# A change to a kernel

A Trainium2 kernel in raw Bass. Each change is traced through the code before it is run; then its result is given, and at the end why.

## The inputs

From the reference program:

~~~python
D_MODEL = 1024
BATCH = 1
SEQ = 1024
DEPTH = 2
DEC_BATCH = 1
DEC_SEQ = 64
PAST_LEN = 256
CHUNK = 64
HEAD_DIM = 64
D_MIX = D_MODEL
RMS_EPS = 1e-6
NEG_INF = -1e30
N_EVEN = (DEPTH + 1) // 2
N_ODD = DEPTH // 2
H_A = (D_MIX // 2) // HEAD_DIM
KVH_A = 2
G_A = H_A // KVH_A
WINDOW = 128
A_LEFT = WINDOW // CHUNK
A_KEEP = min(WINDOW, PAST_LEN)
T5_BUCKETS = 32
T5_MAX_DIST = 128
C_B = D_MIX // 2
H_B = C_B // HEAD_DIM
DECAY_LORA = 64
ICLR_LORA = 64
VRES_LORA = 32
GATE_LORA = 128
LNX_EPS = 64e-5
B_SPLITS = (C_B, DECAY_LORA, C_B, C_B, ICLR_LORA, GATE_LORA)
B_PROJ = sum(B_SPLITS)
H_C = (D_MIX // 2) // HEAD_DIM
C_LEFT = 8
C_KEEP = min(C_LEFT * CHUNK, PAST_LEN)
REL_CLIP = 128
C_D = D_MIX // 2
CONV_W = 31
LN_EPS = 1e-5
D_FF = -(-8 * D_MODEL // (3 * 256)) * 256
E_SPLITS = (H_A * HEAD_DIM, KVH_A * HEAD_DIM, KVH_A * HEAD_DIM, B_PROJ)
O_SPLITS = (H_C * HEAD_DIM, H_C * HEAD_DIM, H_C * HEAD_DIM, 2 * C_D)
E_IN = sum(E_SPLITS)
O_IN = sum(O_SPLITS)
~~~

The reference program's inputs, by name, type and shape:

~~~text
x_prompt: float32 [1, 1024, 1024]
x_sample: float32 [1, 64, 1024]
cache_a_k: float32 [1, 1, 128, 2, 64]
cache_a_v: float32 [1, 1, 128, 2, 64]
state_b_wkv: float32 [1, 1, 8, 64, 64]
state_b_shift: float32 [1, 1, 1792]
cache_c_k: float32 [1, 1, 256, 8, 64]
cache_c_v: float32 [1, 1, 256, 8, 64]
state_d_conv: float32 [1, 1, 30, 512]
norm_mix_g: float32 [2, 1024]
norm_ffn_g: float32 [2, 1024]
norm_final_g: float32 [1024]
t5_table: float32 [32, 8]
w_in_e: float32 [1, 1024, 2560]
w_out_e: float32 [1, 1024, 1024]
a_sink: float32 [1, 8]
b_mu: float32 [1, 1792]
b_w0: float32 [1, 512]
b_w2: float32 [1, 64, 512]
b_a0: float32 [1, 512]
b_a2: float32 [1, 64, 512]
b_g2: float32 [1, 128, 512]
b_kk: float32 [1, 512]
b_ka: float32 [1, 512]
b_rk: float32 [1, 8, 64]
b_lnx_w: float32 [1, 512]
b_lnx_b: float32 [1, 512]
b_v0: float32 [0, 512]
b_v1: float32 [0, 512, 32]
b_v2: float32 [0, 32, 512]
w_in_o: float32 [1, 1024, 2560]
w_out_o: float32 [1, 1024, 1024]
c_rel_table: float32 [1, 8, 257]
d_dw_w: float32 [1, 31, 512]
d_dw_b: float32 [1, 512]
d_ln_g: float32 [1, 512]
d_ln_b: float32 [1, 512]
ffn_w_gate: float32 [2, 1024, 2816]
ffn_w_up: float32 [2, 1024, 2816]
ffn_w_down: float32 [2, 2816, 1024]
~~~

## The kernel

This version passes the check below. Parts that the changes do not touch are left out, as marked.

~~~python
from contextlib import ExitStack
import numpy as np
import concourse.bass as bass
from concourse import mybir
F32 = mybir.dt.float32
F32R = mybir.dt.float32r
ACT = mybir.ActivationFunctionType
ALU = mybir.AluOpType
AX = mybir.AxisListType.X
ds = bass.ds
P = 128
D = 1024
# ... lines 13 to 29 left out
WP = W1 - DEC + P
BLOCKS = 9
WAVE = 3
LEVELS = 6
# ... lines 34 to 43 left out
ZW = UW - (TAPS - 1)
VEC_A, VEC_C = 384, 768
def repeat(eng, start, end, body):
    if end - start <= 1:
        for i in range(start, end):
            body(i)
    else:
        with eng.Fori(start, end) as i:
            body(i)
class Chain:
# ... lines 54 to 63 left out
    def loop(self, start, end, per, body):
        if end - start <= 1:
            for i in range(start, end):
                body(i)
            return
        first = self.n
        with self.eng.Fori(start, end) as i:
            self.extra = (i - start) * per
            body(i)
        assert self.n - first == per, (self.n - first, per)
        self.extra = 0
        self.n = first + per * (end - start)
def trunk(nc, d):
    ctx = ExitStack()
    with ctx:
# ... lines 79 to 113 left out
        def whole(t):
            return t[tuple(slice(None) for _ in t.shape)]
# ... lines 116 to 119 left out
        ident = const("ident", [P, P])
# ... lines 121 to 124 left out
        level_mask = const("level_mask", [P, LEVELS - 1, P])
# ... lines 126 to 138 left out
        at_rt = const("at_rt", [P, 2, WP])
# ... lines 140 to 142 left out
        v_cur = const("v_cur", [P, WP])
# ... lines 144 to 146 left out
        xx = at("xx", [P, 2, 2, WAVE, P], pair0)
        y_sb = at("y_sb", [P, 2, WAVE, P], pair0 + 6144)
        sa = const("sa", [P, 2, WAVE, 4, P])
        y_mid = at("y_mid", [P, W1], cursor[0] - 4 * 2 * WAVE * 4 * P)
        y_var = at("y_var", [P, W1], cursor[0] - 4 * 2 * WAVE * 4 * P + 4 * W1)
        bt_level = const("bt_level", [P, 2, WAVE, P])
        tm = const("tm", [P, WAVE, 4, P])
# ... lines 154 to 159 left out
        bk_hat = const("bk_hat", [P, 2, WAVE * P])
# ... lines 161 to 165 left out
        x0_mask = const("x0_mask", [P, 2, P])
# ... lines 167 to 184 left out
        ln_t = at("ln_t", [P, 4, NT], H0)
        ln_r = at("ln_r", [P, NT], H0 + 4 * tok)
        cursor[0] = hid0
        pick_a = const("pick_a", [P, VEC_A])
        pick_c = const("pick_c", [P, 3, VEC_C])
        table_a = const("table_a", [P, 8])
        table_c = const("table_c", [P, 3, 8])
        vec_sb = const("vec_sb", [P, 2, VEC_C])
        PS = ctx.enter_context(nc.psum_tensor("PS", [P, 8, 512], F32))
        x_home = nc.dram_tensor("x_home", (P, KT, NT), F32, kind="Internal").ap()
        vec_home = nc.dram_tensor("vec_home", (2, 8, VEC_C), F32, kind="Internal")
        names = """first_sums gains_loaded consts_loaded w_loaded0 w_loaded1 w_hi_ready w_lo_ready product_done evac_done
            h_hi_ready h_lo_ready sq_done sum_done stat_done stat_read ms_ready rstd_ready gate_ready
            u_ready hid_ready hid_hi_ready hid_lo_ready dve_chain act_chain pool_chain barrier stored x_saved y_ready
# ... lines 199 to 205 stand in the diff
            p_ready pt_done pt_ev pv_done o_ev sk_ready conv_done z_ready zc_pool_ready
            conv_staged cstate_loaded lnm_done lnc_ready lnv_done lnr_ready lnq_ready lnz_ready silu_ready""".split()
        sm = {n: sem(n) for n in names}
        w_loaded = [sm["w_loaded0"], sm["w_loaded1"]]
        x_loaded = [sem(f"x_loaded{g}") for g in range(NG)]
        stages = [("w_e", 20, KT, 0), ("w_oe", 8, KT, 0)]
        for k0, kn in FFN_GROUPS:
            stages += [("w_gu0", 2 * kn, KT, 2 * k0), ("w_d0", 8, kn, k0)]
        stages += [("w_o", 20, KT, 0), ("w_oo", 8, KT, 0)]
        for k0, kn in FFN_GROUPS:
            stages += [("w_gu1", 2 * kn, KT, 2 * k0), ("w_d1", 8, kn, k0)]
        bases = list(np.cumsum([0] + [s[1] for s in stages]))
        tiles_k = [s[2] for s in stages for _ in range(s[1])]
        n_tiles = int(bases[-1])
# ... lines 220 to 229 left out
        def pe_tile(pe, n, slot, kn, hi, lo, before=None):
# ... lines 231 to 245 left out
        def pe_stage(pe, s, hi, lo, before=None, norm=None, between=None):
# ... lines 247 to 249 left out
            if between:
                between()
# ... lines 252 to 275 left out
        def sp_tile(sp, s, slot, i):
# ... lines 277 to 280 left out
            src = d[name][i + first, :, :, :] if not name.startswith("w_d") else d[name][i, :, first:first + kn, :]
            sp.dma_start(w_raw[slot][:, 0:kn, :], src).then_inc(w_loaded[slot], 16)
# ... lines 283 to 291 left out
        def act_hi(act, j, slot, base, kn):
# ... lines 293 to 295 left out
            act.activation(w_hi[slot][:, 0:kn, :], w_raw[slot][:, 0:kn, :], ACT.Copy).then_inc(sm["w_hi_ready"], 1)
# ... lines 297 to 336 left out
        def act_h(act, norm, h, order):
            for i, g in order:
                c0, cn = GROUPS[g]
                wait_x(act, norm, i, g)
                act.activation(h_hi[:, ds(i, 1), c0:c0 + cn], x[:, ds(i, 1), c0:c0 + cn], ACT.Copy,
# ... lines 342 to 355 left out
        def pool_sq(pool, norm, i, count=1):
            for g, (c0, cn) in enumerate(GROUPS):
# ... lines 358 to 363 left out
                pool.tensor_tensor(sumsq[:, c0:c0 + cn], sumsq[:, c0:c0 + cn], sq_t[:, g, 0:cn],
                                   ALU.add).then_inc(sm["sum_done"], count)
        POOL_SQ = 3
        def dve_first_squares(dve, chain):
            for g, (c0, cn) in enumerate(GROUPS):
                dve.tensor_tensor(rstd[:, c0:c0 + cn], x[:, POOL_SQ, c0:c0 + cn], x[:, POOL_SQ, c0:c0 + cn], ALU.mult)
                n = []
                for i in range(POOL_SQ + 1, KT):
# ... lines 372 to 376 left out
                    n.append(chain.step(dve.tensor_tensor(rstd[:, c0:c0 + cn], rstd[:, c0:c0 + cn], t, ALU.add)))
                chain.wait(n[-1])
            dve.tensor_copy(up_t[:, 0, 0:1], rstd[:, 0:1]).then_inc(sm["first_sums"], 1)
        def dve_rstd(dve, norm):
            for g, (c0, cn) in enumerate(GROUPS):
                n = norm * NG + g
                dve.wait_ge(sm["stat_done"], n + 1)
                dve.tensor_scalar(rstd[:, c0:c0 + cn], PS[:, 6 + n % 2, 0:cn], 1.0 / D, RMS_EPS,
                                  ALU.mult, ALU.add).then_inc(sm["stat_read"], 1)
# ... lines 386 to 408 left out
        def dve_in_even(dve, chain):
# ... lines 410 to 424 left out
            chain(dve.tensor_copy(pb[:, :, 1 + SEQ:2 + SEQ], shift_in[:, :].unsqueeze(2)))
            dve.tensor_copy(shift_out[:, 0, :].unsqueeze(2), pb[:, :, SEQ:SEQ + 1])
            chain(dve.tensor_copy(shift_out[:, 1, :].unsqueeze(2), pb[:, :, PBW - 1:PBW]))
            shifted = []
            for i in range(6):
                for g, (c0, cn) in enumerate(GROUPS):
                    dve_scaled(dve, i + (bases[0] + NPB), i % 2, g, akvq[:, i, c0:c0 + cn])
                for t in range(NPB * i // 6, NPB * (i + 1) // 6):
# ... lines 433 to 435 left out
                    ins = dve.scalar_tensor_tensor(pb[:, t, 1:PBW], shift_t[:, t % 2, :], mu[:, t:t + 1],
                                                   pb[:, t, 1:PBW], ALU.mult, ALU.add)
# ... lines 438 to 504 left out
        def act_hidden(act, s, layer, k0, kn):
            gate = act_gate(act, ACT.Silu, bases[s])
            def work(j, slot):
# ... lines 508 to 510 left out
                for g, (c0, cn) in enumerate(GROUPS):
                    act.wait_ge(sm["hid_ready"], j * NG + (NG * (layer * FT + k0) + g + 1))
                    act.activation(hid_hi[:, ds(j, 1), c0:c0 + cn], hid_t[:, g % 2, 0:cn], ACT.Copy)\
# ... lines 514 to 525 left out
        def dve_residual(dve, s, after=None):
            def pair(j):
                for slot in range(2):
                    i = 2 * j + slot
                    for g, (c0, cn) in enumerate(GROUPS):
                        dve.wait_ge(sm["product_done"], i * NG + (bases[s] * NG + g + 1))
                        dve.tensor_tensor(x[:, ds(i, 1), c0:c0 + cn], PS[:, NG * slot + g, 0:cn],
                                          x[:, ds(i, 1), c0:c0 + cn], ALU.add).then_inc(sm["evac_done"], 1)
# ... lines 534 to 545 left out
        def act_concat(act, layer):
            for i, g in by_group:
                for (a, b), src in concat_source(layer, i, g):
                    ins = act.activation(h_hi[:, i, a:b], src, ACT.Copy)
                ins.then_inc(sm["h_hi_ready"], 1)
        def dve_concat(dve, layer, first):
            for n, (i, g) in enumerate(by_group):
                dve.wait_ge(sm["h_hi_ready"], first + n + 1)
                for (a, b), src in concat_source(layer, i, g):
                    ins = dve.tensor_tensor(h_lo[:, i, a:b], src, h_hi[:, i, a:b].bitcast(F32), ALU.subtract)
                ins.then_inc(sm["h_lo_ready"], 1)
        def block_cols(b):
            return b * P if b < BLOCKS - 1 else W1 - DEC
# ... lines 559 to 562 left out
        halves = [slice(0, HD), slice(HD, P)]
        def over_pairs(loop, between, waves):
            between(0, None)
            def pair(m):
                waves(m)
                between(m + 1, m)
            loop(0, PAIRS - 1, pair)
            waves(PAIRS - 1)
            between(None, PAIRS - 1)
        def rwkv_act(act):
            act.activation(pb[0:HD, 12, 1:PBW], pb[0:HD, 12, 1:PBW], ACT.Tanh).then_inc(sm["squashed"], 1)
            act.activation(pb[:, 13, 1:PBW], pb[:, 13, 1:PBW], ACT.Sigmoid).then_inc(sm["squashed"], 1)
            def between(p, f):
                if p is not None:
# ... lines 577 to 579 left out
                    act.wait_ge(sm["low_done"], 2 * p + 2)
                    act.activation(thirds(at_rt[:, 0, 0:W1]), PS[:, 0:3, 0:G3], ACT.Sigmoid, bias=rc[:, 0:1])\
                       .then_inc(sm["sg_ready"], 1)
                    act.wait_ge(sm["cum_ready"], p + 1)
                    act.activation(at_rt[:, 1, 0:W1], kt_[:, 0:W1], ACT.Exp, scale=-DECAY).then_inc(sm["exp_ready"], 1)
                    act.activation(pinv[:, 0:W1], kt_[:, 0:W1], ACT.Exp, scale=DECAY).then_inc(sm["exp_ready"], 1)
                    act.activation(at_rt[:, 0, 0:W1], at_rt[:, 0, 0:W1], ACT.Exp, scale=-DECAY)\
                       .then_inc(sm["exp_ready"], 1)
                if f is not None:
                    act.wait_ge(sm["var_read"], f + 1)
                    act.activation(y_var[:, :], y_var[:, :], ACT.Ln).then_inc(sm["log_ready"], 1)
                    act.wait_ge(sm["log_ready"], (p if p is not None else PAIRS) + f + 1)
                    act.activation(y_var[:, :], y_var[:, :], ACT.Exp, scale=-0.5).then_inc(sm["vroot_ready"], 1)
                if p is not None:
                    act.wait_ge(sm["ss_read"], p + 1)
# ... lines 595 to 607 stand in the diff
                    for l in range(LEVELS - 1):
                        for h in range(2):
                            act.wait_ge(sm["y_done"], 10 * q + (2 * l + h + 1))
                            act.activation(y_sb[:, h, :, :].rearrange("p b c -> p (b c)"),
                                           PS[:, h, 0:WAVE * P], ACT.Copy).then_inc(sm["ysb_ready"], 1)
                    act.wait_ge(sm["mh_done"], q + 1)
                    for h, r in enumerate(halves):
                        for p in range(2):
# ... lines 616 to 621 stand in the diff
                    ins.then_inc(sm["y_stored"], 1)
            over_pairs(lambda start, end, body: repeat(act, start, end, body), between, waves)
        def rwkv_pool(pool, chain):
            pool.wait_ge(sm["rw_loaded"], 64)
            pool.wait_ge(sm["gated"], 1)
            def between(p, f):
                if p is None:
                    return
                if f is not None:
                    pool.wait_ge(sm["tm_done"], 9 * p)
                pool.tensor_copy(v_cur[:, 0:W1], pb[:, ds(p + 4, 1), 1:PBW].rearrange("p a c -> p (a c)"))\
                    .then_inc(sm["r_staged"], 1)
                pool.tensor_copy(wa2_cur[:, :], wa2[:, ds(p * P, P)]).then_inc(sm["r_staged"], 1)
                pool.tensor_copy(rc[:, :], rw_par[:, ds(p, 1), :].rearrange("p a c -> p (a c)"))\
                    .then_inc(sm["r_staged"], 1)
                pool.wait_ge(sm["r_staged"], 3 * p + 3)
                pool.wait_ge(sm["gated"], p + 1)
                pool.tensor_tensor(rc_end[:, :], rc[:, :], ones[:, 0:9], ALU.mult).then_inc(sm["end_staged"], 1)
                pool.tensor_copy(g2_cur[:, :], g2[:, ds(p * P, P)]).then_inc(sm["end_staged"], 1)
# ... lines 641 to 657 stand in the diff
                                       .broadcast_to([P, 2 * WAVE, P]), ALU.mult).then_inc(sm["mdiag_ready"], 1)
                    for l in range(1, LEVELS - 1):
                        for h in range(2):
                            pool.wait_ge(sm["y_done"], 10 * q + (2 * (l - 1) + h + 1))
# ... lines 662 to 668 stand in the diff
                for g in range(3):
                    last = pe.matmul(PS[:, bank + g, 0:G3], lhs, rhs[rows, g * G3:(g + 1) * G3],
                                     start=True, stop=True)
                return last
            def between(p, f):
                low = pb[:, 12, 1:PBW]
                if f is not None:
                    pe.wait_ge(sm["y_stored"], 3 * f + 4)
                    spread(head_ones[:, :], slice(0, P), at_rt[:, 1, 0:W1], 0).then_inc(sm["mean_done"], 1)
                    pe.wait_ge(sm["s_new"], 17 * f + 17)
                if p is not None:
                    pe.wait_ge(sm["r_staged"], 3 * p + 3)
                    spread(wa2_cur[HD:P, :], halves[1], low, 3).then_inc(sm["low_done"], 1)
                if f is not None:
                    pe.wait_ge(sm["yc_ready"], f + 1)
# ... lines 684 to 686 left out
                if f is not None:
                    spread(head_ones[:, :], slice(0, P), y_var, 3).then_inc(sm["var_done"], 1)
                if p is not None:
                    pe.wait_ge(sm["sg_ready"], 2 * p + 2)
                    pe.wait_ge(sm["ksq_ready"], p + 1)
                    spread(head_ones[:, :], slice(0, P), kt_, 0).then_inc(sm["ss_done"], 1)
                if f is not None:
                    pe.wait_ge(sm["end_staged"], 2 * f + 2)
                    pe.wait_ge(sm["var_read"], f + 1)
                    spread(g2_cur[:, :], slice(0, P), pb[:, 13, 1:PBW], 3).then_inc(sm["zg_done"], 1)
                if p is not None:
                    pe.wait_ge(sm["rk_ready"], p + 1)
                    pe.wait_ge(sm["ss_read"], p + 1)
                    spread(head_ones[:, :], slice(0, P), kk_, 0).then_inc(sm["bonus_done"], 1)
            def waves(m):
# ... lines 702 to 717 stand in the diff
                        pe.wait_ge(sm["sa_ready"], 6 * q + (u + 1))
                        pe.matmul(PS[:, 3 + u % 2, 0:2 * P], bt_[r, cols[b]], at_rt[r, :, cols[b]],
                                  start=True, stop=True)
                        pe.matmul(PS[:, 3 + u % 2, 2 * P:4 * P], kt_[r, cols[b]], at_rt[r, :, cols[b]],
                                  start=True, stop=True)
                        pe.matmul(PS[:, 5 + u % 2, 0:P], at_rt[r, 0, cols[b]], bt_[r, cols[b]],
                                  start=True, stop=True).then_inc(sm["ab_done"], 1)
                pe.wait_ge(sm["tm_ready"], 3 * q + 3)
                pe.wait_ge(sm["sa_ready"], 6 * q + 8)
                for h in range(2):
                    for b in range(WAVE):
                        u = 3 * h + b
                        last = pe.matmul(PS[:, 6, u * HD:(u + 1) * HD], sa[:, h, b, 2, :], tm[:, b, 3, halves[h]],
                                         start=True, stop=True)
# ... lines 732 to 740 stand in the diff
                            last = pe.matmul(PS[:, h, b * P:(b + 1) * P], bt_level[:, h, b, :], xx[:, h, 0, b, :],
                                             start=True, stop=True)
                        last.then_inc(sm["y_done"], 1)
                    for h in range(2):
                        pe.wait_ge(sm["ysb_ready"], 10 * q + (2 * l + h + 1))
                        for b in range(WAVE):
                            if l < LEVELS - 2:
                                pe.matmul(PS[:, 2 + 2 * h, b * P:(b + 1) * P], xx[:, h, 1, b, :], y_sb[:, h, b, :],
                                          start=True, stop=True)
                            last = pe.matmul(PS[:, 3 + 2 * h, b * P:(b + 1) * P], y_sb[:, h, b, :],
                                             xx[:, h, 1, b, :], start=True, stop=True)
                        last.then_inc(sm["xprod_done"], 1)
                pe.wait_ge(sm["akv_ready"], q + 1)
                for h in range(2):
                    pe.wait_ge(sm["xadd"], 10 * q + (8 + h + 1))
                    for b in range(WAVE):
                        pe.matmul(PS[:, h, b * P:b * P + HD], xx[:, h, 1, b, :], tm[:, b, 0, halves[h]],
                                  start=True, stop=True)
                        last = pe.matmul(PS[:, h, b * P + HD:(b + 1) * P], xx[:, h, 1, b, :], akv[:, h, b, :],
                                         start=True, stop=True)
                    last.then_inc(sm["wz_done"], 1)
                pe.wait_ge(sm["wz_ready"], 2 * q + 2)
                for h, r in enumerate(halves):
                    for b in range(WAVE):
                        last = pe.matmul(PS[r, 4, b * P:(b + 1) * P], wz[:, h, b, 0, :], sa[:, h, b, 1, :],
                                         start=True, stop=True)
                last.then_inc(sm["reff_done"], 1)
                for p, rows in enumerate(halves):
                    for h, r in enumerate(halves):
                        for b in range(WAVE):
                            pe.matmul(PS[r, 2 + p, b * P:b * P + HD], wz[rows, h, b, 0, :], tm[rows, b, 1, r],
                                      start=True, stop=True)
                            out = PS[r, 2 + p, b * P + HD:(b + 1) * P]
# ... lines 774 to 779 stand in the diff
                        pe.matmul(out, tm[:, b, 3, r], sa[:, h, b, 3, :], start=b == 0, stop=False,
                                  skip_group_check=True)
                        pe.matmul(out, wz[:, h, b, 1, :], sa[:, h, b, 1, :], start=False, stop=False,
                                  skip_group_check=True)
                steps = 2 * WAVE if w < 2 else 2 * WAVE - 1
                pe.wait_ge(sm["mbd_ready"], q + 1)
                pe.wait_ge(sm["s_init"], q + 1)
                for c in range(steps):
                    if c:
# ... lines 789 to 794 stand in the diff
                    for p in range(2):
                        last = pe.matmul(PS[:, 7, b * P + p * HD:b * P + (p + 1) * HD], s_bd[:, 2 * b + p, :],
                                         r_eff[:, b, halves[p]], start=False, stop=True, skip_group_check=True)
                last.then_inc(sm["yb_done"], 1)
            over_pairs(lambda start, end, body: repeat(pe, start, end, body), between, waves)
        def rwkv_dve(dve, chain):
            for t in (at_rt[:, :, W1:WP], kt_[:, W1:WP], bt_[:, W1:WP], bonus[:, W1:WP], v_cur[:, W1:WP],
                      decay_end[:, :], h_bd[:, :, :]):
                dve.memset(t, 0.0)
            dve.wait_ge(sm["rw_loaded"], 64)
            chain(dve.tensor_scalar(rw_par[:, :, 7:8], rw_par[:, :, 3:4], -1.0, 1.0, ALU.mult, ALU.add))
            dve.memset(s_bd[:, :, :], 0.0).then_inc(sm["gated"], 1)
            dve.memset(wz[:, :, :, :, :], 0.0).then_inc(sm["sa_ready"], 2)
            dve.memset(r_eff[:, :, :], 0.0).then_inc(sm["y_stored"], 1)
            def between(p, f):
                T0, T2, T1 = at_rt[:, 0, 0:W1], at_rt[:, 1, 0:W1], kt_[:, 0:W1]
# ... lines 811 to 815 left out
                if f is not None:
                    dve.wait_ge(sm["mean_done"], f + 1)
                    chain(dve.scalar_tensor_tensor(thirds(y_mid), PS[:, 0:3, 0:G3], -1.0 / HD, thirds(T2),
                                                   ALU.mult, ALU.add))
                    dve.tensor_tensor(y_var[:, :], y_mid[:, :], y_mid[:, :], ALU.mult).then_inc(sm["yc_ready"], 1)
                if p is not None:
                    dve.wait_ge(sm["sg_ready"], 2 * p + 2)
                    for c in range(SEQ // CHUNK + 1):
                        c0 = c * CHUNK if c < SEQ // CHUNK else W1 - DEC
                        n = chain.step(dve.tensor_tensor_scan(kt_[:, c0:c0 + CHUNK], ones[:, 0:CHUNK],
                                                              at_rt[:, 0, c0:c0 + CHUNK], 0.0, ALU.mult, ALU.add))
# ... lines 827 to 830 left out
                if f is not None:
                    dve.wait_ge(sm["var_done"], f + 1)
                    dve.tensor_scalar(thirds(y_var), PS[:, 3:6, 0:G3], 1.0 / HD, LNX_EPS, ALU.mult, ALU.add)\
# ... lines 834 to 841 left out
                if f is not None:
                    dve.wait_ge(sm["vroot_ready"], f + 1)
                    end = chain.step(dve.tensor_tensor(y_mid[:, :], y_mid[:, :], y_var[:, :], ALU.mult))
# ... lines 845 to 847 left out
                if f is not None:
                    dve.wait_ge(sm["end_staged"], 2 * f + 2)
                    chain.wait(end)
                    end = chain.step(dve.tensor_scalar(y_mid[:, :], y_mid[:, :], rc_end[:, 5:6], rc_end[:, 6:7],
                                                       ALU.mult, ALU.add))
# ... lines 853 to 856 left out
                if f is not None:
                    chain.wait(end)
                    end = chain.step(dve.tensor_tensor(y_mid[:, :], y_mid[:, :], tile(f + 4), ALU.add))
                if p is not None:
                    k_step = chain.step(dve.tensor_scalar(T1, T4, rc[:, 3:4], rc[:, 7:8], ALU.mult, ALU.add))
# ... lines 862 to 864 left out
                    k_step = chain.step(dve.tensor_tensor(T1, T1, tile(p), ALU.mult))
                if f is not None:
                    dve.wait_ge(sm["zg_done"], f + 1)
                    chain.wait(end)
                    dve.tensor_tensor(tile_thirds(f + 8), PS[:, 3:6, 0:G3], thirds(y_mid), ALU.mult)\
                       .then_inc(sm["gated"], 1)
                if p is not None:
                    chain.wait(k_step)
                    chain(dve.scalar_tensor_tensor(T5, tile(p + 8), rc[:, 4:5], T1, ALU.mult, ALU.mult))
                    dve.tensor_tensor(T1, T1, T3, ALU.mult).then_inc(sm["rk_ready"], 1)
                    nq = SEQ // CHUNK
                    dve.tensor_copy(decay_end[:, 0:nq].unsqueeze(2),
                                    at_rt[:, 1, 0:SEQ].rearrange("p (n c) -> p n c", c=CHUNK)[:, :, CHUNK - 1:CHUNK])
                    chain(dve.tensor_copy(decay_end[:, nq:nq + 1], at_rt[:, 1, W1 - 1:W1]))
                    chain(dve.tensor_tensor(T2, T2, tile(p + 8), ALU.mult))
# ... lines 880 to 887 stand in the diff
                        ins = dve.tensor_tensor(
                            bk_hat[:, i, blk * P:(blk + n) * P].rearrange("p (a c) -> p a c", c=CHUNK),
# ... lines 890 to 895 stand in the diff
                    dve.wait_ge(sm["y_stored"], 3 * m + (w + 1))
                    dve.wait_ge(sm["s_new"], 17 * m + 6 * w)
                    ins = dve.tensor_copy(s_bd[:, 0, :], s_bd[:, 2 * WAVE, :])
                if w == 2:
                    for r in halves:
                        ins = dve.tensor_copy(s_bd[r, 4, r], state_in[r, ds(m, 1), :].rearrange("p a c -> p (a c)"))
                ins.then_inc(sm["s_init"], 1)
                for h in range(2):
                    for b in range(WAVE):
                        u = 3 * h + b
                        dve.wait_ge(sm["ab_done"], 6 * q + (u + 1))
                        dve.tensor_tensor(sa[:, h, b, :, :], PS[:, 3 + u % 2, :].rearrange("p (a c) -> p a c", a=4),
# ... lines 908 to 913 stand in the diff
                        k0 = 0 if l < LEVELS - 2 else 1
                        dst = xx[:, h, k0:2, :, :].rearrange("p a b c -> p a (b c)")
                        dve.tensor_tensor(dst, PS[:, 2 + 2 * h + k0:4 + 2 * h, 0:WAVE * P], dst, ALU.add)\
                           .then_inc(sm["xadd"], 1)
                for h in range(2):
                    dve.wait_ge(sm["wz_done"], 2 * q + (h + 1))
                    dve.tensor_copy(wz[:, h, :, :, :].rearrange("p b a c -> p (b a c)"), PS[:, h, 0:WAVE * P])\
                       .then_inc(sm["wz_ready"], 1)
                dve.wait_ge(sm["reff_done"], q + 1)
                for blk, n, c0 in wave_runs(w):
# ... lines 924 to 929 stand in the diff
                for r in halves:
                    for p in range(2):
                        ins = dve.tensor_tensor(
                            m_bd[r, p:2 * WAVE:2, r],
                            PS[r, 2 + p, 0:WAVE * P].rearrange("p (b c) -> p b c", b=WAVE)[:, :, 0:HD],
                            m_bd[r, p:2 * WAVE:2, r], ALU.add)
                ins.then_inc(sm["mbd_ready"], 1)
                for c in range(2 * WAVE if w < 2 else 2 * WAVE - 1):
                    dve.wait_ge(sm["s_done"], 17 * m + (6 * w + c + 1))
                    to = 2 * WAVE if w == 2 and c == 3 else c + 1
                    dve.tensor_tensor(s_bd[:, to, :], PS[:, 5, 0:P], h_bd[:, c, :], ALU.add).then_inc(sm["s_new"], 1)
                if w == 2:
                    dve.wait_ge(sm["s_new"], 17 * m + 17)
                    for i, slot in enumerate((2 * WAVE, 2 * WAVE - 1)):
                        for r in halves:
                            dve.tensor_copy(state_out[r, i, ds(m, 1), :].rearrange("p a c -> p (a c)"),
                                            s_bd[r, slot, r]).then_inc(sm["state_ready"], 1)
# ... lines 947 to 953 stand in the diff
            for step in range(UNITS + max(lag for _, lag in parts)):
                for part, lag in parts:
                    if 0 <= step - lag < UNITS:
                        part(step - lag)
        def unit_shape(cfg, b):
            if b < BLOCKS - 1:
                n = min(b + 1, cfg["nb"])
                return P, n, 0, n * P
            return DEC, 0, cfg["cache"], cfg["cache"] * P + DEC
        def att_pe(pe, cfg):
            mem, nb = cfg["mem"], cfg["nb"]
            pe.wait_ge(sm["hk_loaded"], cfg["hk"] + 16 * 10)
            for hd in range(8):
                if hd >= 2:
                    pe.wait_ge(sm["bias_ready"], cfg["bias0"] + hd - 1)
# ... lines 969 to 974 left out
            def token_major_v(m):
                pe.wait_ge(sm["v_staged"], 2 * m + (cfg["v0"] + 2))
                for b in range(BLOCKS):
                    if b % 4 == 0 and b >= 8:
                        pe.wait_ge(sm["vt_ready"], 3 * m + (3 * cfg["v0"] // 2 + b // 4 - 1))
                    last = pe.transpose(PS[:, 4 + (b // 4) % 2, (b % 4) * P:(b % 4 + 1) * P],
                                        mem["vf"][:, b * P:(b + 1) * P], ident[:, :])
# ... lines 982 to 984 left out
            def pair(m):
# ... lines 986 to 989 left out
                def scores(u):
# ... lines 991 to 1000 left out
                    for src, to, width in parts:
                        for c0 in range(0, width, 512):
                            cn = min(512, width - c0)
                            col = to + c0
                            last = pe.matmul(PS[:, base + col // 512, col % 512:col % 512 + cn], q,
                                             src[:, c0:c0 + cn], start=True, stop=True)
                    last.then_inc(sm["sc_done"], 1)
                def turn(u):
# ... lines 1009 to 1013 left out
                    for i in range((width + P - 1) // P):
                        n = min(P, width - i * P)
                        last = pe.transpose(PS[0:n, bank + i // 4, (i % 4) * P:(i % 4 + 1) * P],
                                            mem["s"][:, u % cfg["slots"], i * P:i * P + n], ident[:, :])
# ... lines 1018 to 1041 left out
        def att_act(act, cfg):
            mem = cfg["mem"]
            def token_major_v(m):
                for i in range(3):
# ... lines 1046 to 1048 left out
                    act.activation(mem["vt"][0:rows, 4 * i:4 * i + n, :],
                                   PS[0:rows, 4 + i % 2, 0:n * P].rearrange("p (a c) -> p a c", c=P), ACT.Copy)\
                       .then_inc(sm["vt_ready"], 1)
            def pair(m):
# ... lines 1053 to 1069 left out
                def evac(u):
# ... lines 1071 to 1076 left out
                    for i, n in pieces:
                        ins = act.activation(mem["pt"][:, u % 2, i:i + n, 0:rows],
                                             PS[:, bank + i // 4, 0:n * P].rearrange("p (a c) -> p a c", c=P)[:, :, 0:rows],
                                             ACT.Copy)
                    if width % P:
                        i = whole
                        ins = act.activation(mem["pt"][0:DEC, u % 2, i, 0:rows],
                                             PS[0:DEC, bank + i // 4, (i % 4) * P:(i % 4) * P + rows], ACT.Copy)
# ... lines 1085 to 1089 left out
        def att_pool(pool, cfg, chain):
# ... lines 1091 to 1098 left out
            def pair(m):
                pool.wait_ge(sm["st_done"], UNITS * m + (cfg["unit0"] + 2))
                for h in range(2):
                    pool.tensor_tensor(mem["qz"][:, h, 0:NT], cfg["q"](m),
                                       head_ones[:, h * HD:h * HD + 1].broadcast_to([P, NT]), ALU.mult)\
# ... lines 1104 to 1107 left out
                if not cfg["sink"]:
# ... lines 1109 to 1113 left out
                    for t in range(TAPS - POOL_TAPS, TAPS):
# ... lines 1115 to 1119 left out
                        ins = pool.tensor_tensor(zc_pool[:, :], zc_pool[:, :], tap_pool[:, :], ALU.add)
# ... lines 1121 to 1129 left out
        def att_dve(dve, cfg, chain, taps=None):
# ... lines 1131 to 1148 left out
            def pair(m):
# ... lines 1150 to 1153 left out
                def scores(u):
# ... lines 1155 to 1161 left out
                    for c0 in range(0, width, 512):
                        cn = min(512, width - c0)
                        steps["scores"] = chain.step(dve.scalar_tensor_tensor(
                            mem["s"][0:rows, i, c0:c0 + cn], PS[0:rows, 2 * (u % 2) + c0 // 512, 0:cn],
                            HD ** -0.5, mem["bias"][0:rows, ds(2 * m + h, 1), bias0 + c0:bias0 + c0 + cn]
                            .rearrange("p a c -> p (a c)"), ALU.mult, ALU.add))
# ... lines 1168 to 1180 left out
                def total(u):
# ... lines 1182 to 1184 left out
                    steps["total"] = chain.step(dve.tensor_tensor(st[0:rows, i, 1:2], st[0:rows, i, 1:2],
                                                                  st[0:rows, i, 3:4], ALU.add))
# ... lines 1187 to 1214 left out
            chain.loop(0, PAIRS, cfg["chain"], pair)
        def conv_taps(chain, dve):
# ... lines 1217 to 1219 left out
            def taps(m, part):
                if part is None:
                    chain.wait(last["tap"])
                    dve.wait_ge(sm["zc_pool_ready"], m + 1)
                    dve.tensor_tensor(z_buf[:, ds(m, 1), 0:SEQ].rearrange("p a c -> p (a c)"), zc[:, 0:SEQ],
                                      zc_pool[:, 0:SEQ], ALU.add)
                    dve.tensor_tensor(z_buf[:, ds(m, 1), SEQ:NT].rearrange("p a c -> p (a c)"), zc[:, ZW - DEC:ZW],
                                      zc_pool[:, ZW - DEC:ZW], ALU.add).then_inc(sm["z_ready"], 1)
                    return
                for t in range(DVE_TAPS * part // (2 * UNITS), DVE_TAPS * (part + 1) // (2 * UNITS)):
                    src = u_buf[:, ds(m, 1), t:t + ZW].rearrange("p a c -> p (a c)")
                    if t == 0:
                        ins = dve.tensor_scalar(zc[:, :], src, cc[:, 0:1], cc[:, TAPS:TAPS + 1], ALU.mult, ALU.add)
                    else:
                        chain.wait(last["tap"])
                        ins = dve.scalar_tensor_tensor(zc[:, :], src, cc[:, t:t + 1], zc[:, :], ALU.mult, ALU.add)
# ... lines 1236 to 1240 left out
        def ln_pe(pe):
            for src, bank, done in ((z_buf, 0, sm["lnm_done"]), (ln_t, 4, sm["lnv_done"])):
                for i in range(4):
                    if bank:
                        pe.wait_ge(sm["lnq_ready"], i + 1)
                    for g in range(4):
                        last = pe.matmul(PS[:, bank + g, 0:QN], ones[:, :], src[:, i, g * QN:(g + 1) * QN],
                                         start=i == 0, stop=i == 3)
                last.then_inc(done, 1)
        def ln_dve(dve, chain):
            dve.wait_ge(sm["lnm_done"], 1)
            for i in range(4):
                dve.scalar_tensor_tensor(quarters(z_buf[:, i, :]), PS[:, 0:4, 0:QN], -1.0 / 512,
                                         quarters(z_buf[:, i, :]), ALU.mult, ALU.add).then_inc(sm["lnc_ready"], 1)
            dve.wait_ge(sm["lnv_done"], 1)
            dve.tensor_scalar(quarters(ln_r[:, :]), PS[:, 4:8, 0:QN], 1.0 / 512, LN_EPS, ALU.mult, ALU.add)\
# ... lines 1257 to 1274 left out
        cfg_a = dict(nb=2, cache=1, mem=mem_a, sink=True, unit0=0, hk=0, bias0=0, q0=0, v0=0, chain=54,
                     slots=6, lag=2, turns=2, shared_v=True,
                     keys=lambda m, c0, cn: akvq[:, 0, c0:c0 + cn], kslot=lambda m: slice(0, 1),
# ... lines 1278 to 1288 left out
        def _(sp):
# ... lines 1290 to 1295 left out
            for name, t in (("ones", ones), ("pick_a", pick_a), ("pick_c", pick_c), ("table_a", table_a),
                            ("table_c", table_c), ("mu", mu), ("shift_in", shift_in), ("rw_par", rw_par),
                            ("ident", ident), ("flip", flip), ("head_ones", head_ones), ("sa_mask", sa_mask),
                            ("level_mask", level_mask), ("conv_par", conv_par), ("sink", sink)):
# ... lines 1300 to 1308 left out
            for t, name in ((wa2, "wa2"), (g2, "g2"), (x0_mask, "x0_mask"), (state_in, "state_in")):
# ... lines 1310 to 1315 left out
            def attention_loads(mem, which, nb, length, kc, vc):
                for hd in range(8):
                    src = bass.AP(tensor=vec_home, offset=(which * 8 + hd) * VEC_C, ap=[[1, P], [1, nb * P]])
                    sp.dma_start(mem["hankel"][:, hd, :], src).then_inc(sm["hk_loaded"], 16)
# ... lines 1320 to 1353 left out
        def _(pe):
# ... lines 1355 to 1365 left out
            pe_stage(pe, 0, h_hi, h_lo, h_groups_first(pe, 0), norm=0, between=bias_values)
# ... lines 1367 to 1542 left out
def shape_constants():
# ... lines 1544 to 1546 left out
    before, upto = same & (s < t), same & (s <= t)
    c = {"ident": np.eye(P), "flip": np.eye(P)[::-1], "ones": np.ones((P, P)), "head_ones": s // HD == t // HD,
# ... lines 1549 to 1551 left out
    c["level_mask"] = np.stack([off_diagonal(2 ** l) for l in range(1, LEVELS)], 1)
    c["x0_mask"] = np.stack([off_diagonal(1).T, off_diagonal(1)], 1)
# ... lines 1554 to 1568 left out
def lay_out(a):
    f = {}
    cols = rwkv_columns()
    heads = np.concatenate([np.arange(h * HD, (h + 1) * HD) for h in HEAD_ORDER])
    f["x"] = feature_major(np.concatenate([a["x_prompt"][0], a["x_sample"][0]], 0))
    f["w_e"] = weight_tiles(a["w_in_e"][0][:, np.concatenate([768 + cols, np.arange(512, 768), heads])])
# ... lines 1575 to 1585 left out
    f["mu"] = a["b_mu"][0][cols].reshape(NPB, P).T
    f["shift_in"] = a["state_b_shift"][0, 0][cols].reshape(NPB, P).T
# ... lines 1588 to 1593 left out
    f["sink"] = np.broadcast_to(a["a_sink"][0][HEAD_ORDER], (P, 8))
# ... lines 1595 to 1612 left out
def kernel(**inputs):
# ... lines 1614 to 1624 left out
    def token_major(t):
        return t.transpose(2, 1, 0).reshape(t.shape[2], -1)
    y = token_major(r["out_y"])
    akv = [r["out_akv"][:, i].T.reshape(192, 2, HD) for i in range(2)]
    ckv = [token_major(r["out_ckv"][:, 4 * i:4 * i + 4]).reshape(576, 8, HD) for i in range(2)]
# ... lines 1630 to 1632 left out
    conv = [token_major(r["out_conv"][:, :, i]) for i in range(2)]
# ... lines 1634 to 1638 left out
~~~

## The check

Each version is built for the chip and then run in the instruction-level simulator with its race detector on. The run must end, and the outputs must be finite and agree with the reference within bounds. A version can fail by a data race, a semaphore race, a deadlock, NaN or inf, wrong values, a read of memory that it has not written, or a refusal by the build. The simulator fills memory that was never written with NaN and refuses most reads of bytes that still belong to an earlier tile.

## Change 1, to the kernel above

~~~diff
--- before.py
+++ after.py
@@ -199,7 +199,7 @@
             vec_done vec_copied vec_stored
             rw_loaded squashed r_staged low_done sg_ready cum_ready exp_ready ksq_ready
             ss_done ss_read log_ready root_ready end_staged var_read rk_ready bonus_done prep_ready hat_ready tm_done tm_ready ab_done sa_ready
-            x_init bt_ready y_done ysb_ready xprod_done xadd akv_done akv_ready wz_done wz_ready reff_done
+            x_init x_init1 bt1_ready bt_ready y_done ysb_ready xprod_done xadd akv_done akv_ready wz_done wz_ready reff_done
             r_ready mh_done mdiag_ready hbd_ready mbd_ready s_init s_done s_new yb_done y_stored mean_done
             yc_ready var_done vr_ready vroot_ready zg_done gated state_ready
             hk_loaded hk_done bias_ready q_staged v_staged vtr_done vt_ready sc_done st_done max_ready exp_done
@@ -595,13 +595,16 @@
                     act.activation(kt_[:, 0:W1], kt_[:, 0:W1], ACT.Ln).then_inc(sm["log_ready"], 1)
                     act.wait_ge(sm["log_ready"], 1 if f is None else p + f + 2)
                     act.activation(kt_[:, 0:W1], kt_[:, 0:W1], ACT.Exp, scale=-0.5).then_inc(sm["root_ready"], 1)
+            def token_major(q):
+                for blk in range(WAVE):
+                    act.wait_ge(sm["tm_done"], 3 * q + (blk + 1))
+                    act.activation(tm[:, blk, :, :], PS[:, blk, :].rearrange("p (a b) -> p a b", a=4),
+                                   ACT.Copy).then_inc(sm["tm_ready"], 1)
             def waves(m):
                 for w in range(3):
                     q = 3 * m + w
-                    for blk in range(WAVE):
-                        act.wait_ge(sm["tm_done"], 3 * q + (blk + 1))
-                        act.activation(tm[:, blk, :, :], PS[:, blk, :].rearrange("p (a b) -> p a b", a=4),
-                                       ACT.Copy).then_inc(sm["tm_ready"], 1)
+                    if w == 0:
+                        token_major(q)
                     act.wait_ge(sm["akv_done"], q + 1)
                     act.activation(akv[:, :, :, :].rearrange("p h b c -> p (h b c)"), PS[:, 6, 0:6 * HD],
                                    ACT.Copy).then_inc(sm["akv_ready"], 1)
@@ -616,6 +619,8 @@
                             act.activation(h_bd[r, p:2 * WAVE:2, r],
                                            PS[r, 2 + p, 0:WAVE * P].rearrange("p (b c) -> p b c", b=WAVE)[:, :, HD:P],
                                            ACT.Copy).then_inc(sm["hbd_ready"], 1)
+                    if w < 2:
+                        token_major(q + 1)
                     act.wait_ge(sm["yb_done"], q + 1)
                     for blk, n, c0 in wave_runs(w):
                         ins = act.activation(at_rt[:, 1, c0:c0 + n * P], PS[:, 7, blk * P:(blk + n) * P], ACT.Copy)
@@ -641,17 +646,16 @@
             def waves(m):
                 for w in range(3):
                     q = 3 * m + w
-                    for h in range(2):
-                        pool.wait_ge(sm["sa_ready"], 6 * q + (2 + (3 if h == 0 else 6)))
-                        pool.tensor_tensor(bt_level[:, h, :, :], sa[:, h, :, 0, :],
-                                           level_mask[:, 0:1, :].broadcast_to([P, WAVE, P]), ALU.mult)\
-                            .then_inc(sm["bt_ready"], 1)
-                        chain(pool.tensor_tensor(xx[:, h, 1, :, :], sa[:, h, :, 0, :],
-                                                 x0_mask[:, 1:2, :].broadcast_to([P, WAVE, P]), ALU.mult))
-                        pool.tensor_tensor(xx[:, h, :, :, :].rearrange("p a b c -> p (a b) c"),
-                                           xx[:, h, :, :, :].rearrange("p a b c -> p (a b) c"),
-                                           ident[:, :].unsqueeze(1).broadcast_to([P, 2 * WAVE, P]), ALU.add)\
-                            .then_inc(sm["x_init"], 1)
+                    pool.wait_ge(sm["sa_ready"], 6 * q + 5)
+                    pool.tensor_tensor(bt_level[:, 0, :, :], sa[:, 0, :, 0, :],
+                                       level_mask[:, 0:1, :].broadcast_to([P, WAVE, P]), ALU.mult)\
+                        .then_inc(sm["bt_ready"], 1)
+                    chain(pool.tensor_tensor(xx[:, 0, 1, :, :], sa[:, 0, :, 0, :],
+                                             x0_mask[:, 1:2, :].broadcast_to([P, WAVE, P]), ALU.mult))
+                    pool.tensor_tensor(xx[:, 0, :, :, :].rearrange("p a b c -> p (a b) c"),
+                                       xx[:, 0, :, :, :].rearrange("p a b c -> p (a b) c"),
+                                       ident[:, :].unsqueeze(1).broadcast_to([P, 2 * WAVE, P]), ALU.add)\
+                        .then_inc(sm["x_init"], 1)
                     pool.wait_ge(sm["y_stored"], q + 1)
                     pool.tensor_tensor(m_bd[:, :, :], ident[:, :].unsqueeze(1).broadcast_to([P, 2 * WAVE, P]),
                                        decay_end[:, 2 * WAVE * w:2 * WAVE * (w + 1)].unsqueeze(2)
@@ -662,7 +666,7 @@
                             pool.tensor_tensor(bt_level[:, h, :, :], sa[:, h, :, 0, :],
                                                level_mask[:, l:l + 1, :].broadcast_to([P, WAVE, P]), ALU.mult)\
                                 .then_inc(sm["bt_ready"], 1)
-            over_pairs(lambda start, end, body: chain.loop(start, end, 6, body), between, waves)
+            over_pairs(lambda start, end, body: chain.loop(start, end, 3, body), between, waves)
         def rwkv_pe(pe):
             pe.wait_ge(sm["squashed"], 2)
             def spread(lhs, rows, rhs, bank):
@@ -702,16 +706,22 @@
                 pe.wait_ge(sm["gated"], m + 1)
                 for w in range(3):
                     wave(m, w)
+            def token_major(w, b, half):
+                cols = slice(block_cols(WAVE * w + b), block_cols(WAVE * w + b) + P)
+                sources = [at_rt[:, 0, cols], bk_hat[:, 0, b * P:(b + 1) * P],
+                           bk_hat[:, 1, b * P:(b + 1) * P], v_cur[:, cols]]
+                for i in (2 * half, 2 * half + 1):
+                    last = pe.transpose(PS[:, b, i * P:(i + 1) * P], sources[i], ident[:, :])
+                if half:
+                    last.then_inc(sm["tm_done"], 1)
             def wave(m, w):
                 q = 3 * m + w
                 cols = [slice(block_cols(WAVE * w + b), block_cols(WAVE * w + b) + P) for b in range(WAVE)]
-                pe.wait_ge(sm["hat_ready"], q + 1)
-                pe.wait_ge(sm["y_stored"], q + 1)
-                for b in range(WAVE):
-                    for i, src in enumerate([at_rt[:, 0, cols[b]], bk_hat[:, 0, b * P:(b + 1) * P],
-                                             bk_hat[:, 1, b * P:(b + 1) * P], v_cur[:, cols[b]]]):
-                        last = pe.transpose(PS[:, b, i * P:(i + 1) * P], src, ident[:, :])
-                    last.then_inc(sm["tm_done"], 1)
+                if w == 0:
+                    pe.wait_ge(sm["hat_ready"], q + 1)
+                    for b in range(WAVE):
+                        token_major(0, b, 0)
+                        token_major(0, b, 1)
                 for h, r in enumerate(halves):
                     for b in range(WAVE):
                         u = 3 * h + b
@@ -732,9 +742,12 @@
                 last.then_inc(sm["akv_done"], 1)
                 for l in range(LEVELS - 1):
                     for h in range(2):
-                        pe.wait_ge(sm["bt_ready"], 10 * q + (2 * l + h + 1))
+                        if l or not h:
+                            pe.wait_ge(sm["bt_ready"], 9 * q + (1 if l == 0 else 2 * l + h))
                         if l == 0:
-                            pe.wait_ge(sm["x_init"], 2 * q + (h + 1))
+                            pe.wait_ge(sm["x_init1"] if h else sm["x_init"], q + 1)
+                            if h:
+                                pe.wait_ge(sm["bt1_ready"], q + 1)
                         else:
                             pe.wait_ge(sm["xadd"], 10 * q + (2 * (l - 1) + h + 1))
                         for b in range(WAVE):
@@ -774,6 +787,7 @@
                             pe.matmul(out, tm[rows, b, 1, r], wz[rows, h, b, 1, :], start=True, stop=False)
                             last = pe.matmul(out, tm[rows, b, 2, r], tm[rows, b, 3, r], start=False, stop=True)
                 last.then_inc(sm["mh_done"], 1)
+                pe.wait_ge(sm["y_stored"], q + 1)
                 for b in range(WAVE):
                     for h, r in enumerate(halves):
                         out = PS[r, 7, b * P:(b + 1) * P]
@@ -789,6 +803,10 @@
                         pe.wait_ge(sm["s_new"], 17 * m + (6 * w + c))
                     pe.matmul(PS[:, 5, 0:P], m_bd[:, c, :], s_bd[:, c, :], start=True, stop=True)\
                       .then_inc(sm["s_done"], 1)
+                    if w < 2:
+                        if c == 0:
+                            pe.wait_ge(sm["hat_ready"], q + 2)
+                        token_major(w + 1, c // 2, c % 2)
                 pe.wait_ge(sm["s_new"], 17 * m + (6 * w + 5))
                 pe.wait_ge(sm["r_ready"], q + 1)
                 for b in range(WAVE):
@@ -880,8 +898,7 @@
                     dve.wait_ge(sm["bonus_done"], p + 1)
                     chain(dve.tensor_tensor(tile_thirds(p + 4), PS[:, 0:3, 0:G3], thirds(v_cur[:, 0:W1]), ALU.mult))
                     dve.wait_ge(sm["gated"], p + 1)
-            def wave(m, w):
-                q = 3 * m + w
+            def hats(w):
                 for blk, n, c0 in wave_runs(w):
                     ends = decay_end[:, 2 * (WAVE * w + blk):2 * (WAVE * w + blk + n)]
                     for i, src in enumerate((bt_, kt_)):
@@ -890,6 +907,10 @@
                             src[:, c0:c0 + n * P].rearrange("p (a c) -> p a c", c=CHUNK),
                             ends.unsqueeze(2).broadcast_to([P, 2 * n, CHUNK]), ALU.mult)
                 ins.then_inc(sm["hat_ready"], 1)
+            def wave(m, w):
+                q = 3 * m + w
+                if w == 0:
+                    hats(0)
                 if w == 0:
                     ins = dve.memset(s_bd[:, 0, :], 0.0)
                 else:
@@ -908,6 +929,16 @@
                                           sa_mask[:, :, :], ALU.mult)
                         dve.tensor_tensor(xx[:, h, 0, b, :], PS[:, 5 + u % 2, 0:P], x0_mask[:, 0, :],
                                           ALU.mult).then_inc(sm["sa_ready"], 1)
+                dve.wait_ge(sm["sa_ready"], 6 * q + 8)
+                chain(dve.tensor_tensor(xx[:, 1, 1, :, :], sa[:, 1, :, 0, :],
+                                        x0_mask[:, 1:2, :].broadcast_to([P, WAVE, P]), ALU.mult))
+                dve.tensor_tensor(xx[:, 1, :, :, :].rearrange("p a b c -> p (a b) c"),
+                                  xx[:, 1, :, :, :].rearrange("p a b c -> p (a b) c"),
+                                  ident[:, :].unsqueeze(1).broadcast_to([P, 2 * WAVE, P]), ALU.add)\
+                   .then_inc(sm["x_init1"], 1)
+                dve.tensor_tensor(bt_level[:, 1, :, :], sa[:, 1, :, 0, :],
+                                  level_mask[:, 0:1, :].broadcast_to([P, WAVE, P]), ALU.mult)\
+                   .then_inc(sm["bt1_ready"], 1)
                 for l in range(LEVELS - 1):
                     for h in range(2):
                         dve.wait_ge(sm["xprod_done"], 10 * q + (2 * l + h + 1))
@@ -924,6 +955,8 @@
                     ins = dve.tensor_tensor(r_eff[:, blk:blk + n, :].rearrange("p b c -> p (b c)"),
                                             PS[:, 4, blk * P:(blk + n) * P], at_rt[:, 1, c0:c0 + n * P], ALU.add)
                 ins.then_inc(sm["r_ready"], 1)
+                if w < 2:
+                    hats(w + 1)
                 dve.wait_ge(sm["mh_done"], q + 1)
                 dve.wait_ge(sm["mdiag_ready"], q + 1)
                 dve.wait_ge(sm["hbd_ready"], 4 * q + 4)
@@ -947,7 +980,7 @@
             def waves(m):
                 for w in range(3):
                     wave(m, w)
-            over_pairs(lambda start, end, body: chain.loop(start, end, 33, body), between, waves)
+            over_pairs(lambda start, end, body: chain.loop(start, end, 36, body), between, waves)
         UNITS = 2 * BLOCKS
         TURN_CREDIT = 6
         def in_turn(*parts):
~~~

### Trace

1. The hunks in order.
- Names: new semaphores `x_init1`, `bt1_ready`.
- ACT: the copy `PS[:, blk, :]` to `tm` becomes `token_major(q)`, called at w == 0 and, for q+1, after the `h_bd` copies when w < 2.
- POOL: level 0 is built for h = 0 only (`bt_level[:, 0]`, `xx[:, 0]`); chain count 6 to 3.
- PE: `token_major(w, b, half)` transposes into banks 0..2; the `y_stored` wait leaves the wave start.
- PE: new waits on `bt_ready` (9 per wave), `x_init`, `x_init1`, `bt1_ready`.
- PE: `y_stored >= q+1` moves before the bank 7 matmuls.
- PE: next-wave transposes inside the `s_done` loop, after `hat_ready >= q+2`.
- DVE: `hats(w)` split out; h = 1 level 0 added; `hats(w+1)` after `r_ready`; chain count 33 to 36.

2. Counts. POOL `bt_ready`: 1 + 4 x 2 = 9 per wave. PE wants 9q+1 (l=0, h=0), 9q+2 (l=1, h=0), 9q+9 (l=4, h=1); these match POOL's order. `x_init`, `x_init1`, `bt1_ready` rise once per wave, waited at q+1. `hat_ready`: hats(0), (1), (2) per pair give 1, 2, 3 for m = 0; PE waits 1, then 2 and 3 inside waves 0 and 1. `tm_done`: for w < 2, steps = 6, c = 0..5 gives (b, half) = (0,0) to (2,1), three increments. Chains: POOL 1 x 3 = 3; DVE 33 + 3 = 36. All agree.

3. Banks 0..2 overwritten early. In wave q, PE transposes into bank 0 after the c = 0 `s_done` matmul, bank 1 at c = 2, bank 2 at c = 4. Do their readers finish first?
- Banks 0 and 1: DVE's `wz` copy; PE waited `wz_ready >= 2q+2`. ACT's `y_sb` copies; PE waited `ysb_ready` through 10q+10.
- Bank 2: ACT's `h_bd` copies and DVE's `m_bd` adds. PE waited `mbd_ready >= q+1`, which DVE raises on the last add, issued after `hbd_ready >= 4q+4`. The bank 2 adds are not the last instruction, but the Trainium skill, PSUM page, gives VectorE's queue as strict FIFO, and PE's c = 4 transpose also follows `s_new >= 17m+6w+4`.
Next writers are wave q+1's level matmuls into banks 0, 1, 2, all after `pe.wait_ge(sm["tm_ready"], 3 * q + 3)` of that wave, so ACT has read the transposes. Closed.

4. ACT writes `tm` for wave q+1 during wave q. The readers of `tm` are PE's `mh` matmuls and the bank 7 matmuls (`tm[:, b, 3, r]`), both before the step loop. ACT waits `tm_done >= 3(q+1)+blk+1`, raised on a later PE transpose, and the Trainium skill, PSUM page, states that matmuls start and complete in program order. The overwrite is therefore ordered.

5. `hats(w+1)` writes `bk_hat`. Its previous readers are PE's transposes for wave q. DVE has waited `reff_done >= q+1`, raised on a later matmul. `bk_hat` has its own `const` storage, and `bt_`, `kt_`, `decay_end` are only read in the printed wave code. The write is safe.

6. The removed `y_stored` wait. ACT's `y_stored` copies read bank 7 and write `at_rt[:, 1, ...]` over wave q-1's columns.
- Bank 7: the moved wait precedes its first write.
- `at_rt`: PE's `ab` matmuls read `at_rt[r, :, cols[b]]`. Waves 0 and 1 cover columns 0..383 and 384..767, wave 2 covers 768 upward; each is disjoint from the previous wave's. ACT's write comes after `yb_done`, after PE's reads.
- Banks 3..6 for `ab` in wave q+1: bank 5's last reader is DVE's sixth `s_new` add, while PE waits only `s_new >= 17m+6w+5` before bank 7. Is the u = 0 write to `PS[:, 5, 0:P]` in wave q+1 ordered after that sixth read?

7. Following that question with m = 0, w = 0. PE's loop waits `s_new >= c` for c = 1..5, issues the c = 5 matmul (`s_done` = 6), then waits `s_new >= 5` again. DVE's c = 5 add reads `PS[:, 5, 0:P]` after `s_done >= 6` and raises `s_new` to 6. PE's later waits in wave 0: `r_ready >= 1`, raised before that add.

Before the change, wave 1 began with `hat_ready >= 2`. The old hats stood at the start of DVE's wave 1, after the c = 5 add in DVE's queue, so that wait covered the read. After the change `hat_ready` = 2 is raised in wave 0 before the `s_new` loop, and wave 1 opens with no such wait.

Wave 1's first wait is `sa_ready >= 6*1 + 1 = 7`. `sa_ready` starts at 2 from the `wz` memset and gains 6 in wave 0, so it reads 8 early in wave 0; the wait passes at once. Any further wait before the u loop would stand in the diff, and lines 702 to 717 show none.

The new PE transposes at c = 5 wait on nothing from DVE. PE's chain after `s_done` = 6 is: two transposes, six bank 7 matmuls, then u = 0, ending in `pe.matmul(PS[:, 5 + u % 2, 0:P], ...)`. No semaphore links DVE's read of bank 5 to this write. The `y_stored` wait does not help, and it now comes later. This is a PE write and a DVE read of the same bytes, unordered; the Trainium skill, PSUM page, says such a pair collides and is not arbitrated. It recurs between w = 1 and w = 2 (`s_new` 12 needed, 11 awaited). At w = 2, steps = 5 and the wait of 17m+17 covers the last read.

8. New DVE instructions. `sa_ready >= 6q+8` covers all six `xx[:, h, 0, b]` writes and the `sa` writes ahead of them. The `chain` orders the mask product before the identity add. Operands are SBUF starting at partition 0, legal on DVE.
- `bt_level[:, 1]`: previous reader is PE's level 4 of wave q-1, before `ab_done` of wave q, which DVE waited on.
- POOL rewrites `bt_level[:, 1]` at l = 1 after `y_done >= 10q+2`, which follows `bt1_ready`.
- DVE's `xadd` on `xx[:, 1]` follows `xprod_done`, which follows `x_init1`.
All ordered.

9. Deadlock. ACT's `token_major(q+1)` waits on `tm_done` from PE's step loop. PE there needs `y_stored >= q+1` (ACT's previous wave), `mbd_ready`, `s_new` and `hat_ready`; ACT raised `hbd_ready` before blocking. No cycle forms.

10. Weighing. The counts, the builds of the chains and the moved `tm` and `bk_hat` accesses hold. One fault stands: wave 1's `ab` matmul into `PS[:, 5, 0:P]` has no ordering after DVE's last `s_new` read of wave 0. The missing edge exists on every schedule, first at m = 0, w = 1. DVE's add is probably done in time, so values may be right, but the race detector should report the unordered PSUM pair. The forecast is a data race.

Verdict before the run: it fails with a data race (chance of passing: 7 in 100).

### Result

The version failed with a data race.

~~~text
PsumBankConflict: PSUM bank conflict (core 0): DVE READ(PS) and the earlier PE WRITE(PS) both use PSUM bank 5, partitions 0-31, and nothing orders them: the earlier instruction is PE instruction #1678 and engine DVE is only synchronized with PE instructions through #1667.
Prior Instruction I-1625 :  PE Matmult out=[dt.float32@PS_set+2560:[[4096, 128], [1, 128]]] in=[dt.float32@bt__90_set+384:[[1153, 64], [1, 128]], dt.float32@at_rt_88_set+384:[[2306, 64], [1, 128]]] start_tensor_calc=True stop_tensor_calc=True tile_size=(64, 128) tile_position=(0, 0)  update:S[ab_done]++1
Current Instruction I-14130 : DVE TensorTensor wait:S[s_done]>=R[DVE_tmp_14127] out=[dt.float32@s_bd_107_set+768:[[896, 128], [1, 128]]] in=[dt.float32@PS_set+2560:[[4096, 128], [1, 128]], dt.float32@h_bd_106_set+640:[[768, 128], [1, 128]]] op=AluOpType.add  update:S[s_new]++1
~~~

## Trying a fix

Step 7 found this fault. PE #1678 is the earlier Matmult into bank 5 (I-1625, raising `ab_done`); DVE's `s_new` add (I-14130) knows PE only through #1667. A repair owes waves 1 and 2 an opening `s_new` wait, counting the previous wave's sixth add.

~~~diff
--- before.py
+++ after.py
@@ -723,4 +723,6 @@
                         token_major(0, b, 0)
                         token_major(0, b, 1)
+                else:
+                    pe.wait_ge(sm["s_new"], 17 * m + 6 * w)
                 for h, r in enumerate(halves):
                     for b in range(WAVE):
~~~

Waves 1 and 2 of each pair now open after 6 and 12 adds, so bank 5 is free; `mh_done` also carries that order to ACT's next `h_bd` writes. Wave 0 is covered by the wait of 17f+17 in `between`. The adds need only `s_done` values already issued, so no cycle forms, and chain counts stay. The remaining risk is a hidden race around the moved `y_stored` wait or in left-out lines; passing is likely. Chance of passing: 85 in 100.

The patched version passed the check.

The pass confirms that the missing order was the last add of the previous wave against the u = 0 matmul. The patch cures the fault and keeps the early transposes and the split of the level 0 work. The wait need not stand at the wave's head: any place on PE after the c = 5 matmul and before the bank 5 matmul of u = 0 would order this pair. No hunk was tested alone, and the patched version was not run on a chip.

## Why change 1 failed

The rule behind step 7 is to guard PSUM by bank and quadrant with semaphores. Before the change, `pe.wait_ge(sm["hat_ready"], q + 1)` at the head of waves 1 and 2 ordered the previous wave's last add before the next write to bank 5, through DVE's queue order alone. A chip would raise `PSUM_COLLISION` where the two accesses overlap, and the add would read overwritten data where the write came first; this version was not run on one.

The trace in hindsight. Step 7 decided it, with the right pair, bank and counts, and its "No semaphore links DVE's read of bank 5 to this write" holds.

Step 10's "DVE's add is probably done in time" was a guess, and the message goes against it: the PE write is the prior instruction.

Step 4's list of `tm` readers is incomplete. The `akv_done` matmuls (`tm[:, b, 3, halves[h]]`) and the `wz_done` matmuls (`tm[:, b, 0, halves[h]]`) also read it. Both precede the step loop on PE, so the conclusion stands.

Step 5 took the separate storage of `bk_hat` from its printed `const` line, but where `bt_`, `kt_` and `decay_end` lie is not printed. The pass of the patched version shows that the check found no second fault in what steps 2 to 6, 8 and 9 cover.

To carry over. When a change moves a semaphore increment earlier in an engine's queue or drops a wait at the head of a loop trip, list every access that the old wait covered only by queue position, and check that each is still ordered, by some chain of waits, before the conflicting access that the old wait held back. In PSUM, accesses by two engines to one bank and quadrant conflict even when their bytes differ.
